# A change to a kernel

A Trainium2 kernel in raw Bass. Each change is traced through the code before it is run; then its result is given, and at the end why.

## The inputs

From the reference program:

~~~python
D_MODEL = 1024
BATCH = 1
SEQ = 512
DEPTH = 1
N_MIXERS = 2
N_META = 16
FOX_HEADS = 16
FOX_HEAD_DIM = D_MODEL // FOX_HEADS
FOX_Q_BLOCK = 128
HGRN_EXPAND = 128
HGRN_HEADS = D_MODEL // HGRN_EXPAND
HGRN_DK = HGRN_EXPAND
HGRN_DV = D_MODEL // HGRN_HEADS
HGRN_CHUNK = 64
FFN_HIDDEN = -(-8 * D_MODEL // (3 * 256)) * 256
N_FOX = (DEPTH + N_MIXERS - 1) // N_MIXERS
N_HGRN = DEPTH // N_MIXERS
EPS = 1e-6
CHUNK = 64
D_CONV = D_MODEL
CONV_K = 31
SSM_EXPAND = 2
D_INNER = SSM_EXPAND * D_MODEL
SSM_HEADDIM = 64
SSM_HEADS = D_INNER // SSM_HEADDIM
SSM_GROUPS = 4
SSM_HPG = SSM_HEADS // SSM_GROUPS
SSM_STATE = 128
SSM_CONV_K = 4
N_BRANCHES = 2
IN_GLU = 2 * D_CONV
IN_Z = D_INNER
IN_XBC = D_INNER + 2 * SSM_GROUPS * SSM_STATE
IN_DT = SSM_HEADS
IN_GATE = N_BRANCHES * D_MODEL
D_IN_PROJ = IN_GLU + IN_Z + IN_XBC + IN_DT + IN_GATE
MOE_GROUPS = 8
MOE_EXPERTS_PER_GROUP = 8
N_EXPERTS = MOE_GROUPS * MOE_EXPERTS_PER_GROUP
MOE_TOP_K = 2
D_FF_EXPERT = D_MODEL // 2
def setup_inputs(seed=0):
    out = dict(first_inputs(seed))
    for name, value in second_inputs(seed + 1).items():
        if name != "x":
            out[name + "_2"] = value
    return out
def setup_inputs(seed=0):
    import zlib
    import numpy as np
    out = dict(_drawn_inputs(seed))
    spreads = {}
    factors = {'attn_norm': 6.557,
     'ffn_norm': 3.544,
     'fox_q_norm': 8.0,
     'fox_k_norm': 8.0,
     'b_ada_2': 2.958,
     'norm1_g_2': 7.913,
     'cv_dw_b_2': 8.0,
     'cv_ln_g_2': 8.0,
     'cv_ln_b_2': 8.0,
     'ssm_conv_b_2': 8.0,
     'd_skip_2': 168.803,
     'ssm_norm_g_2': 8.0,
     'norm2_g_2': 6.317,
     'b_grp_2': 8.0,
     'b_er_2': 8.0,
     'final_g_2': 23.86}
    for name, (base, spread) in spreads.items():
        noise = np.random.default_rng([zlib.crc32(name.encode()), seed]).standard_normal(out[name].shape)
        drawn = base * np.exp(spread * noise) if base else spread * noise
        out[name] = jnp.asarray(drawn.astype(out[name].dtype))
    for name, factor in factors.items():
        out[name] = (out[name] * factor).astype(out[name].dtype)
    return out
~~~

## The kernel

This version passes the check below. Parts that the changes do not touch are left out, as marked.

~~~python
from collections import namedtuple
from contextlib import ExitStack
import numpy as np
import concourse.bass as bass
from concourse import mybir
F32 = mybir.dt.float32
U32 = mybir.dt.uint32
I32 = mybir.dt.int32
F32R = mybir.dt.float32r
ALU = mybir.AluOpType
ACT = mybir.ActivationFunctionType
AX = mybir.AxisListType.X
T = 512
NM = 16
L = T + NM
# ... lines 16 to 23 left out
CONST_COLS = [("ident", 128), ("ones", 128), ("bones", 128), ("ustrict", 128), ("cmask", 128), ("smask", 128),
              ("iota8", 8), ("iota64", 64), ("tok", 4), ("eps", 1), ("sel4", 1), ("sel16", 16), ("half", 1), ("val", 8), ("one_eps", 2), ("eps2", 1), ("zero", 8)]
PARAM_COLS = [("attn_norm", 8), ("ffn_norm", 8), ("final_norm", 8), ("qg", 1), ("kg", 1), ("bf", 1), ("norm1", 8),
# ... lines 27 to 36 left out
PO, PN = offsets(PARAM_COLS)
# ... lines 38 to 41 left out
DMA_SEMS = ["const", "in0", "in1", "in2", "in3", "param", "ol", "c_d", "nck0", "nck1", "w0", "w1", "w2", "w3", "m0", "m1", "m2", "m3", "m4",
            "spill", "sgs0", "sgs1", "yspill", "ysp0", "ysp1", "y01", "ymix", "sgb", "x2b", "rw", "n2d0", "n2d1", "scat",
            "xg0", "xg1", "yo0", "yo1", "g2", "g2b", "acs_d", "ab0", "ab1", "ab2", "out"]
SEMS = ["sq", "sq_used", "dg", "lo_p", "lo_d", "hn", "hnm", "hn_hi", "sc", "gr_hi", "gr_lo", "gr_used",
        "nsq", "nrm", "lp_d", "lp_a", "cscan", "nckm", "qk", "sdone", "pmax", "pexp", "prec", "pnorm", "pv", "o_hi", "o_lo",
        "fn", "fn_hi", "hid_hi", "hid_lo", "x2", "n1", "n1_hi", "uzero", "cv", "xbc", "bc", "alog", "acs",
        "tk_d", "tk2", "cvc", "cvn", "cv_s", "cv_hi", "xs", "cb", "mrel", "mexp", "mm", "xd", "yg", "yl",
        "y_hi", "mx", "x2r", "m_hi", "m_lo", "n2s", "n2", "rt_d", "rt_a", "wk", "ohs", "kp", "ovi", "slot", "list", "asn",
        "xt", "sl", "ht", "fc_a", "fc_d", "res", "dve_c"]
LOOP_SEMS = ["load", "gather", "xt", "xtc", "h", "hc", "ht", "silu", "mul", "y", "yc", "store", "next", "end", "pad"]
Use = namedtuple("Use", "bank n full free ap")
# ... lines 53 to 55 left out
class Banks:
    def __init__(self, ps, full, free):
        self.ps, self.full, self.free = ps, full, free
        self.turn, self.count, self.uses = 0, [0] * 8, {}
    def take(self, *key, bank=None, skip=()):
        if bank is None:
            while self.turn % 8 in skip:
                self.turn += 1
            bank = self.turn % 8
            self.turn += 1
        assert key not in self.uses, key
        self.uses[key] = Use(bank, self.count[bank], self.full[bank], self.free[bank], self.ps[:, bank, :])
        self.count[bank] += 1
# ... lines 69 to 73 left out
    def wait_ge(self, sem, value):
        if self.seen.get(id(sem), 0) < value:
            self.seen[id(sem)] = value
            self.engine.wait_ge(sem, value)
class Count:
    def __init__(self, sem):
        self.sem, self.n = sem, 0
    def next(self):
        self.n += 1
        return self.sem
def norm_at(stage, j):
    if stage == "k":
        return (j - 5 if j > 4 else None), (j - 4 if j >= 4 else None)
    if stage == "v":
        return (3 + j if j < 5 else None), (4 + j if j < 4 else None)
    if stage == "q":
        return (6 + j if j >= 2 else None), (7 + j if j >= 1 else None)
    return 14 + j, (15 if j == 0 else None)
def conv_tiles(q):
    out = [(what, nt) for nt in (2 * q, 2 * q + 1) for what in ("ua", "ub")]
    return out + [(what, nt) for what in ("xbc", "cg") for nt in (2 * q, 2 * q + 1)]
def state_tiles():
    out = [("xbc", 8 + j) for j in range(4)]
    for g in range(4):
        z = [("z", 4 * g + i) for i in range(4)]
        x = [("xbc", 12 + 4 * g + j) for j in range(4)] if g < 3 else [("eg", nt) for nt in range(NG, 8)]
        out += z[0:3] + x[0:2] + z[3:4] + x[2:4]
    return out
def bank_table(ps):
    t = ps.take
    def ada(n):
        t("ada", n)
        t("adb", n)
    def norm(stage, j, skip=()):
        done = norm_at(stage, j)[0]
        if done is not None:
            for seg in range(2 if done < 8 else 1):
                t("nm", done, seg, skip=skip)
    t("x")
    t("xq")
    t("xb")
    t("xm")
    for c in range(2):
        if c:
            t("km", c)
        for nt in range(4 * c, 4 * c + 4):
            t("k", nt)
            norm("k", nt)
            if nt == 1:
                t("km", 0)
        t("ks", c)
        ada(c)
    t("f", 0)
    t("f", 1)
    for c in range(2):
        t("vm", c)
        for tt in range(4):
            t("v", c, tt)
        held = {ps("v", c, tt).bank for tt in range(4)}
        for kk in range(4):
            norm("v", 4 * c + kk, held)
        t("vs", c)
        ada(2 + c)
    for nt in range(8):
        t("q", nt)
        norm("q", nt)
        if nt % 4 == 3:
            ada(4 + nt // 4)
    for nt in range(8):
        t("g", nt)
        if nt < 2:
            norm("g", nt)
        if nt == 1:
            ada(6)
    ps.before = list(ps.count)
    for m in range(32 + 3):
        if 2 <= m < 34:
            t("t", m - 2, bank=4)
            t("tm", m - 2, bank=7)
        if m >= 3 and (m - 3) % 4 == 0:
            t("o", (m - 3) // 4, bank=6)
# ... lines 155 to 163 stand in the diff
            t("hg", nt)
            t("hu", nt)
            if nt in (1, 3, 5):
# ... lines 167 to 173 stand in the diff
    taps = {6, 7}
    for q in range(4):
        for what, nt in conv_tiles(q):
            t(what, nt, skip=taps)
        if q == 0:
            t("dt", skip=taps)
        if q == 1:
            t("dtt", skip=taps)
    t("red", skip=taps)
    held = taps | {ps("red").bank}
    for tt in range(4):
        t("bt", tt, skip=held)
    t("eg", 0, skip=held)
    t("acc", skip=held)
    t("eg", 1, skip=held)
    t("sb", skip=held)
    t("eg", 2, skip=held)
    t("sc", skip=held)
    t("eg", 3)
    t("ln")
    t("lnb")
    t("eg", 4)
    t("eg", 5)
    for nt in range(8):
        t("co", nt)
    for j in range(4):
# ... lines 200 to 206 left out
            t("xt", g, c)
        for c in range(3):
            t("st", g, c)
        t("z", p + 2)
        t("yo", p)
        t("yd", p)
        t(*(("xbc", n) if g < 3 else ("eg", NG)))
        if g > 0:
            t("gn", g - 1)
        t("yo", p + 1)
        t("yd", p + 1)
        if g > 0:
            t("gnb", g - 1)
        t(*(("xbc", n + 1) if g < 3 else ("eg", NG + 1)))
        t("z", p + 3)
        t("yo", p + 2)
        t("yd", p + 2)
        if g < 3:
            t("xbc", n + 2)
            t("xbc", n + 3)
        t("yo", p + 3)
        t("yd", p + 3)
    t("gn", 3)
    t("gnb", 3)
    t("rx")
    for nt in range(8):
# ... lines 233 to 239 stand in the diff
    for tt in range(4):
        for half in range(2):
            t("tok", tt, half, "n2")
    for tt in range(4):
        if tt == 2:
            t("pos")
        for half in range(2):
            t("tok", tt, half, "h2", skip={ps("pos").bank} if tt > 1 else ())
    t("list")
    t("ov")
    def gather(q):
        t("mx", q, 0)
        t("mx", q, 1)
    gather(0)
    for n in range(NE + 2):
        if n < NE:
            if n % 2 == 0 and n + 2 < NE:
                gather(n // 2 + 1)
            t("mh", n)
        if 1 <= n <= NE:
            t("mt", n - 1)
        if n >= 2:
            t("my", n - 2)
def weight_table(a, RG, RR, wf, wdt, sem):
    loads, grans, filled = [], [], [0, 0]
    def load(*parts):
# ... lines 266 to 268 left out
        for off, (nk, n), src in parts:
# ... lines 270 to 279 left out
    def rows(w, c0):
# ... lines 281 to 300 left out
    def ada(n):
        ap = load((0, (8, 512), wrows(a["w_ada"], 0, 8, 512 * n, 512)))
        ada_load[n] = (len(loads) - 1, ap.rearrange("p (k n) -> p k n", k=8))
# ... lines 304 to 307 left out
    ada(0)
    rows(fw, 2048)
    ada(1)
    rows(fw, 2560)
    ada(2)
    block(fw, 0)
    ada(3)
    block(fw, 512)
    ada(4)
    block(fw, 3072)
    ada(5)
    block(fw, 3584)
    ada(6)
    block(a["fox_w_out"], 0)
    block(a["fox_w_out"], 512)
    ada(7)
    for k0, n in HALVES:
        for nt in range(k0, k0 + n, 2):
            two(a["ffn_w_in"], 128 * nt, FH + 128 * nt)
            if nt < 8:
                ada(8 + nt // 2)
# ... lines 329 to 332 left out
    for q in range(4):
        for half in range(2):
            tiles(*[at[what] + 128 * nt for what, nt in conv_tiles(q)[4 * half:4 * half + 4]])
# ... lines 336 to 353 left out
    for t, (_, raw) in enumerate(grans):
        _, nk, n = raw.shape
# ... lines 356 to 359 left out
def granule_uses(ps, gr_used):
# ... lines 361 to 367 left out
    for nt in range(8):
        whole("k", nt)
    whole("f", 0)
    for c in range(2):
        for _ in range(3):
# ... lines 373 to 375 left out
        for nt in range(8):
            whole(what, nt)
    for half, (k0, nk) in enumerate(HALVES):
        for nt in range(k0, k0 + nk):
            whole("hg", nt)
            whole("hu", nt)
        for c in range(2):
            for _ in range(4):
                partly()
            for j in range(4):
                whole("fo", half, 4 * c + j)
# ... lines 387 to 391 left out
    for nt in range(NG):
        whole("eg", nt)
    for nt in range(8):
# ... lines 395 to 397 left out
    for c in range(2):
        for _ in range(4):
# ... lines 400 to 402 left out
    for nt in range(8):
        whole("mo", nt)
    return out
def build_program(nc, a):
    with ExitStack() as ctx:
# ... lines 408 to 410 left out
        free = [ctx.enter_context(nc.semaphore(f"free{b}")) for b in range(8)]
# ... lines 412 to 424 left out
        PS = ctx.enter_context(nc.psum_tensor("ps", [128, 8, 512], F32))
        RR = parts["ring_r"]
        PSF = PS[:, :, :].rearrange("p a b -> p (a b)")
        ps = Banks(PS, full, free)
# ... lines 429 to 435 left out
        def pc(name, k):
            at, _ = PO[name]
            return PR[:, at + k:at + k + 1]
# ... lines 439 to 452 left out
        last_gran = {ld: t for t, (ld, _) in enumerate(grans)}
        TMP = [SCR[:, 0:528], SCR[:, 528:1056]]
# ... lines 455 to 458 left out
        hT = view(0, 8, L)
        hnH, hnL = parts_at(4224, 8), parts_at(25984, 8)
        hnm = cols(CBM[:, 0:256], 8)
        kT, v = view(8448, 8, L), view(13696, 4, D)
        vm = view(31184, 1, D)[0:NM, 0, :]
        qT, gT = view(17792, 8, T), view(21888, 8, T)
        oH, oL = parts_at(8448, 8)[:, :, 0:T], parts_at(17792, 8)
        FL = view(30656, 4, L)[0:16]
# ... lines 467 to 470 left out
        PTM = [view(6832 + 256 * i, 2, 128)[0:NM] for i in range(2)]
# ... lines 472 to 495 left out
        ymix2, x2b, y01, SG = view(24576, 8, T), view(0, 8, T), view(8192, 8, T), view(20480, 8, T)
# ... lines 497 to 499 left out
        n2 = view(27648, 8, T)
# ... lines 501 to 544 left out
        for i, (name, nk) in enumerate([("x", 8), ("fn", 8), ("fin", 16), ("ln", 8)] + [(("gn", g), 4) for g in range(4)] + [("n2", 8)]):
            sums[name] = (at, at - i)
            at += nk
        diags = {name: i + 2 for i, name in enumerate(["x", "fn", "fin", "ln", ("gn", 0), ("gn", 1), ("gn", 2), ("gn", 3), "rx", "n2"])}
        on_dve = {"x": (0, 1, 3, 5, 7), "fn": (1, 3, 5, 7), "n1": tuple(range(8)), "ln": (1, 3, 5, 7), "y": tuple(range(1, 16, 2))}
        lows, n_lows = {}, {"lo_p": 0, "lo_d": 0}
        for name, nk in (("x", 8), ("fn", 8), ("n1", 8), ("ln", 8), ("y", 16)):
# ... lines 552 to 555 left out
        def released(i):
# ... lines 557 to 565 left out
            n = [n for n, (ld, _) in ada_load.items() if ld == i][0]
            return [(ps("ada", n).full, ps("ada", n).n + 1)]
# ... lines 568 to 575 left out
        before9 = [[ld.value for ld in loads if ld.slot is s] for _, s in ring9]
# ... lines 577 to 590 left out
        XF = Split(fH, fL, lambda k: lows["fn", k])
        XH = [Split(hidH, hidL, lambda k, k0=k0: (sem["hid_lo"], k0 + k + 1)) for k0, _ in HALVES]
# ... lines 593 to 598 left out
        def pe(e):
# ... lines 600 to 620 left out
            def pair(uses, X, k0=0, first=True, last=True):
                gs = [granule() for _ in uses]
# ... lines 623 to 626 left out
                for k in range(nk):
                    w.wait_ge(*X.ready(k0 + k))
                    for use, (_, wh, wl) in zip(uses, gs):
# ... lines 630 to 634 left out
            def filler(out, n):
                for _ in range(n):
# ... lines 637 to 644 left out
            def sum_row(name, j, nk, off=0):
                rows0, _ = sums[name]
                u = ps(*name) if type(name) is tuple else ps(name)
                w.wait_ge(sem["sq"], rows0 + j + 1)
                if j == 0:
                    w.wait_ge(u.free, u.n)
                    if name == "x":
                        w.wait_ge(ps("xq").free, ps("xq").n)
                for tt in range(4):
                    rows = TMP[j % 2][:, off + 128 * tt:off + 128 * tt + 128]
                    out, by = u.ap[:, tt:tt + 1], ones[:, 0:1]
                    if name == "fin":
                        both = u.ap[:, 0:8].rearrange("p (s t) -> p t s", s=2)[:, tt, :]
                        out, by = (both, C("one_eps")) if j % 2 == 0 else (u.ap[:, 4 + tt:5 + tt], by)
                    m = e.matmul(out, rows, by, start=j == 0 and tt == 0, stop=False)
                if name == "x":
                    m = e.matmul(ps("xq").ap[0:NM, 0:1], TMP[j % 2][:, 0:NM], ones[:, 0:1], start=j == 0, stop=j == nk - 1)
                    if j == nk - 1:
                        m.then_inc(ps("xq").full, 1)
                if j == nk - 1:
                    n = 8 if name == "fin" else 4
                    m = e.matmul(u.ap[:, 0:n], ones[0:1, :], C("zero", 0, 1)[:, 0:n], start=False, stop=True)
                m.then_inc(u.full if j == nk - 1 else sem["sq_used"], 1)
            def sum_rows(name, nk, off=0):
                for j in range(nk):
                    sum_row(name, j, nk, off)
# ... lines 671 to 675 left out
            def ada(n):
                u, u2 = ps("ada", n), ps("adb", n)
                i, aw = ada_load[n]
                w.wait_ge(loads[i].slot, loads[i].value)
                w.wait_ge(sem["sc"], 1)
                w.wait_ge(u.free, u.n)
                for k in range(8):
                    g = k % 4
                    m = e.matmul(u.ap[32 * g:32 * g + 32], SC[:, k:k + 1].broadcast_to([128, 32]), aw[:, k, :], start=k < 4, stop=k >= 4)
                m.then_inc(u.full, 1)
                w.wait_ge(u.free, u.n + 1)
                w.wait_ge(u2.free, u2.n)
                for j in range(4):
                    m = e.matmul(u2.ap[:, j:j + 1], ADAP[:, j * 128:(j + 1) * 128], C("sel4"), start=True, stop=True)
                m.then_inc(u2.full, 1)
# ... lines 691 to 707 left out
            sum_rows("x", 8, NM)
# ... lines 709 to 711 left out
            e.matmul(u.ap[:, 0:NM], ones[0:NM, :], RST[0:NM, T:L], start=True, stop=True).then_inc(u.full, 1)
            fill(5, "k", 0)
            pair([ps("k", 0), ps("k", 1)], XN)
            for c in range(2):
# ... lines 716 to 725 left out
                ada(c)
# ... lines 727 to 730 left out
            for k in range(8):
                m = e.matmul(u.ap[0:16, :NM], wf[:, k, :], hnm[:, k, 0:NM], start=k == 0, stop=k == 7)
            m.then_inc(u.full, 1)
            for c in range(2):
                ld = grans[9 + 4 * c][0]
                meta(ps("vm", c), ld, RG[:, (ld % 2) * WC:(ld % 2 + 1) * WC].rearrange("p (k n) -> p k n", k=8))
                for kk in range(4):
                    _, wh, wl = granule()
# ... lines 739 to 757 left out
                ada(2 + c)
            for nt in range(8):
                whole("q", nt, X=XN)
                head_norm("q", nt)
                if nt % 4 == 3:
                    ada(4 + nt // 4)
            for nt in range(8):
# ... lines 765 to 767 left out
                if nt == 1:
                    ada(6)
            def scores(m):
                i, qt = divmod(m, 4)
                ln = NM + 128 * (qt + 1)
# ... lines 773 to 783 left out
            def transposes(m):
# ... lines 785 to 787 left out
                for hh in range(2):
                    for j in range(m % 4 + 1):
                        ins = e.transpose(PS[:, 4 + hh, j * 128:(j + 1) * 128], PB[m % 3][hh][:, NM + 128 * j:NM + 128 * (j + 1)], ident)
# ... lines 791 to 793 left out
                for hh in range(2):
                    ins = e.transpose(u.ap[0:NM, hh * 128:(hh + 1) * 128], PB[m % 3][hh][:, 0:NM], ident)
# ... lines 796 to 800 left out
                    w.wait_ge(u.free, u.n)
                for ut in (ps("t", m), ps("tm", m)):
                    w.wait_ge(ut.free, ut.n + 1)
                if m == 0:
                    w.wait_ge(ps("vs", 1).free, ps("vs", 1).n + 1)
                    for tt in range(4):
                        w.wait_ge(ps("v", 1, tt).free, ps("v", 1, tt).n + 1)
                for j in range(-1, qt + 1):
                    for hh in range(2):
                        h = 2 * i + hh
                        out = u.ap[64 * hh:64 * hh + 64, qt * 128:(qt + 1) * 128]
                        if j < 0:
                            ins = e.matmul(out, vm[:, 64 * h:64 * h + 64], PTM[m % 2][:, hh, :], start=True, stop=False)
                        else:
                            ins = e.matmul(out, v[:, j, 64 * h:64 * h + 64], PT[m % 2][:, hh, j * 128:(j + 1) * 128], start=False, stop=j == qt)
                ins.then_inc(pv_done(m)[0], 1)
            for b in range(8):
                w.wait_ge(free[b], ps.before[b])
            for m in range(32 + 3):
                if m < 32:
                    scores(m)
                    filler(PS[64:128, 7, 0:256], (2, 0, 0, 1)[m % 4])
                if 2 <= m < 34:
                    transposes(m - 2)
                if m >= 3:
                    values(m - 3)
            for nt in range(8):
# ... lines 828 to 834 stand in the diff
            pair([ps("hg", 0), ps("hu", 0)], XF)
            for half, (k0, nk) in enumerate(HALVES):
                for nt in range(k0, k0 + nk):
                    if nt > 0:
                        whole("hg", nt, X=XF)
                        whole("hu", nt, X=XF)
                    if nt in (1, 3, 5):
                        ada(9 + nt // 2)
                for c in range(2):
                    for r in (0, 8):
# ... lines 845 to 851 stand in the diff
            def conv_sum(k):
                u = ps("red")
                w.wait_ge(sem["cv"], k + 1)
                if k == 0:
                    w.wait_ge(u.free, u.n)
                m = e.matmul(u.ap, ones, cv[:, k, :], start=k == 0, stop=k == 7)
                if k == 7:
                    m.then_inc(u.full, 1)
            pair([ps(*key) for key in conv_tiles(0)[0:2]], X1)
            for q in range(4):
                for key in conv_tiles(q)[0 if q else 2:]:
                    whole(*key, X=X1)
                if q == 0:
                    whole("dt", X=X1, m=32)
                if q == 1:
                    ud, u = ps("dt"), ps("dtt")
                    w.wait_ge(ud.free, ud.n + 1)
                    w.wait_ge(u.free, u.n)
                    for c in range(4):
                        m = e.transpose(u.ap[:, c * 32:c * 32 + 32], dtT[:, c * 128:(c + 1) * 128], C("ident", 0, 32)[:, 0:32])
                    m.then_inc(u.full, 1)
            for tt in range(4):
                u = ps("bt", tt)
                w.wait_ge(u.free, u.n)
                w.wait_ge(sem["bc"], 4)
                for g in range(4):
                    m = e.transpose(u.ap[:, g * 128:(g + 1) * 128], Bf[:, g, tt * 128:(tt + 1) * 128], ident)
# ... lines 879 to 905 left out
            sum_rows("ln", 8)
# ... lines 907 to 933 left out
            def group_sum(g):
                for k in range(4):
                    sum_row(("gn", g), k, 4)
# ... lines 937 to 961 left out
                whole("z", 4 * g + 2, X=X1)
                pair_b(g, 0)
                n = 12 + 4 * g
                whole(*(("xbc", n) if g < 3 else ("eg", NG)), X=X1)
                if g > 0:
                    group_sum(g - 1)
                pair_b(g, 1)
                if g > 0:
                    spread(("gn", g - 1), "gnb", g - 1)
                whole(*(("xbc", n + 1) if g < 3 else ("eg", NG + 1)), X=X1)
                whole("z", 4 * g + 3, X=X1)
                pair_b(g, 2)
                if g < 3:
                    for j in range(2, 4):
                        whole("xbc", n + j, X=X1)
                pair_b(g, 3)
            group_sum(3)
            fill(2, "gnb", 3)
            spread(("gn", 3), "gnb", 3)
            spread("rx", "rx")
            fill(4, "so", 0)
            pair([ps("so", 0), ps("so", 1)], XY[1], last=False)
            for c in range(2):
                for r in (1, 0):
                    for j in range(2 if (c, r) == (0, 1) else 0, 4):
                        u = ps("so", 4 * c + j)
# ... lines 988 to 994 stand in the diff
            w.wait_ge(sem["rw"], 16)
            w.wait_ge(u.free, u.n)
            for k in range(8):
                w.wait_ge(sem["n2"], k + 1)
                m = e.matmul(u.ap[0:72], RW[:, k, :], n2[:, k, :], start=k == 0, stop=k == 7)
            m.then_inc(u.full, 1)
            u, u2 = ps("lg"), ps("lgt")
            w.wait_ge(u.free, u.n + 1)
            w.wait_ge(u2.free, u2.n)
            for tt in range(4):
                m = e.transpose(u2.ap[:, 128 * tt:128 * tt + 72], LGT[:, tt * 128:(tt + 1) * 128], C("ident", 0, 72)[:, 0:72])
            m.then_inc(u2.full, 1)
            def by_token(tt, what, src):
                for half in range(2):
                    u = ps("tok", tt, half, what)
                    w.wait_ge(u.free, u.n)
                    for j in range(4):
                        m = e.transpose(u.ap[:, j * 128:(j + 1) * 128], src[:, 4 * half + j, tt * 128:(tt + 1) * 128], ident)
                    m.then_inc(u.full, 1)
            for tt in range(4):
                by_token(tt, "n2", n2)
            by_token(0, "h2", x2b)
            by_token(1, "h2", x2b)
            u = ps("pos")
            w.wait_ge(sem["ohs"], 1)
            w.wait_ge(u.free, u.n)
# ... lines 1021 to 1023 left out
            by_token(2, "h2", x2b)
            by_token(3, "h2", x2b)
# ... lines 1026 to 1037 left out
            def rows(q):
                i = q % 2
                w.wait_ge(sem[f"xg{i}"], 16 * (q // 2 + 1))
                for half in range(2):
                    u = ps("mx", q, half)
                    w.wait_ge(u.free, u.n)
                    for j in range(4):
                        k = 4 * half + j
# ... lines 1046 to 1079 left out
            rows(0)
            for n in range(NE + 2):
                if n < NE:
                    if n % 2 == 0 and n + 2 < NE:
                        rows(n // 2 + 1)
# ... lines 1085 to 1124 left out
        def act(e):
# ... lines 1126 to 1146 left out
            def square_row(name, k, src, n, gain=1.0):
                rows0, sums0 = sums[name]
                if k >= 2:
                    w.wait_ge(sem["sq_used"], sums0 + k - 1)
                e.activation(TMP[k % 2][:, :n], src, ACT.Square, scale=gain).then_inc(sem["sq"], 1)
# ... lines 1152 to 1157 left out
            def head_norm(stage, j):
# ... lines 1159 to 1164 left out
                if new is not None:
                    if new < 8:
                        x, n, u = kT[:, new, :], L, ps("k", new)
# ... lines 1168 to 1178 left out
            def ada(n):
                to_adap(ps("ada", n), ps("adb", n))
            e.dma_start(CS[:, :], a["consts"]).then_inc(sem["const"], 16)
            for i in range(4):
                e.dma_start(hT[:, 2 * i:2 * i + 2, :], a["xT"][:, 2 * i:2 * i + 2, :]).then_inc(sem[f"in{i}"], 16)
            e.dma_start(PR[:, :], a["params"]).then_inc(sem["param"], 16)
            for k in range(8):
                w.wait_ge(sem[f"in{k // 2}"], 16)
                square_row("x", k, hT[:, k, :], L)
# ... lines 1188 to 1190 left out
            evict(ST[0:NM, 4:5], u, ACT.Sqrt, src=u.ap[0:NM, 0:1], scale=1.0 / D, bias=C("eps", 0, NM))
            split_to(1)
            for k in range(8):
                w.wait_ge(sem["hn"], k + 1)
                e.activation(hnH[:, k, :], TMP[k % 2][:, NM:L], ACT.Copy).then_inc(sem["hn_hi"], 1)
# ... lines 1196 to 1198 left out
            for c in range(2):
# ... lines 1200 to 1202 left out
                for nt in range(4 * c, 4 * c + 4):
                    next_tile()
                    evict(kT[:, nt, NM:L], ps("k", nt), ACT.Copy)
# ... lines 1206 to 1208 left out
                ada(c)
            next_tile()
            u = ps("f", 0)
            evict(FL[:, 0, NM:L], u, ACT.Identity, src=u.ap[0:16], bias=P("bf", 0, 16))
            u = ps("f", 1)
            evict(FL[:, 0, 0:NM], u, ACT.Identity, src=u.ap[0:16, :NM], bias=P("bf", 0, 16))
            w.wait_ge(sem["lp_d"], 1)
            e.activation(FL[:, 1, :], FL[:, 1, :], ACT.Exp).then_inc(sem["lp_a"], 1)
            for c in range(2):
# ... lines 1218 to 1225 left out
                ada(2 + c)
            for nt in range(8):
# ... lines 1228 to 1230 left out
                if nt % 4 == 3:
                    ada(4 + nt // 4)
            for nt in range(8):
                next_tile()
                evict(gT[:, nt, :], ps("g", nt), ACT.Sigmoid)
                if nt < 2:
                    head_norm("g", nt)
                if nt == 1:
                    ada(6)
            for m in range(32 + 3):
                if m < 32:
                    ln = NM + 128 * (m % 4 + 1)
                    for hh in range(2):
                        pb, n = PB[m % 3][hh][:, :ln], 2 * m + hh
                        w.wait_ge(sem["pmax"], n + 1)
                        e.activation(pb, pb, ACT.Exp, bias=NMX[:, n:n + 1], accum_out=SUM[:, n:n + 1]).then_inc(sem["pexp"], 1)
                if 2 <= m < 34:
                    u = ps("t", m - 2)
                    at = 128 * ((m - 2) % 4 + 1)
                    if m >= 4:
                        w.wait_ge(*pv_done(m - 4))
                    w.wait_ge(u.full, u.n + 1)
                    evict(PT[m % 2][:, :, 0:at], u, ACT.Copy, src=PS[:, 4:6, 0:at])
                    u = ps("tm", m - 2)
                    evict(PTM[m % 2], u, ACT.Copy, src=cols(u.ap[0:NM, 0:256], 2))
                if m >= 3 and (m - 3) % 4 == 3:
                    i = (m - 3) // 4
# ... lines 1258 to 1277 stand in the diff
                    if nt >= 4:
                        w.wait_ge(sem["hid_lo"], nt - 3)
                    evict(HTM[nt % 4], ps("hg", nt), ACT.Silu)
                    next_tile()
                    u = ps("hu", nt)
                    w.wait_ge(u.free, u.n + 1)
                    if nt == HALVES[1][0]:
                        uf = ps("fo", 0, 7)
                        w.wait_ge(uf.full, uf.n + 1)
# ... lines 1287 to 1299 stand in the diff
            w.wait_ge(u.full, u.n + 1)
            e.activation(ST[:, 4:8], u.ap[:, 4:8], ACT.Sqrt, scale=1.0 / D, bias=C("eps2"))
            evict(ST[:, 8:12], u, ACT.Sqrt, src=u.ap[:, 0:4], scale=1.0 / D, bias=C("eps"))
            w.wait_ge(sem["x2"], 8)
            e.dma_start(a["x2_d"], x2).then_inc(sem["spill"], 16)
            for k in range(8):
                w.wait_ge(sem["n1"], k + 1)
                e.activation(n1H[:, k, :], TMP[k % 2][:, :T], ACT.Identity, bias=modcol(0, k)).then_inc(sem["n1_hi"], 1)
            def silu_bc(nt):
                w.wait_ge(sem["xbc"], nt + 1)
                x = (Bf, Cf)[nt // 4][:, nt % 4, :]
                e.activation(x, x, ACT.Silu).then_inc(sem["bc"], 1)
            def raw_xbc(n):
                next_tile()
                evict(RAW[n % 4 if n < 8 else n % 2][:, 3:3 + T], ps("xbc", n), ACT.Copy)
            for q in range(4):
                w.wait_ge(sem["uzero"], 1)
                for nt in (2 * q, 2 * q + 1):
                    next_tile()
                    next_tile()
                    evict(u_rows[:, nt, 30:UW], ps("ua", nt), ACT.Sigmoid)
                if q >= 2:
                    for nt in (2 * q - 4, 2 * q - 3):
                        silu_bc(nt)
                if q == 3:
                    w.wait_ge(sem["lp_d"], 2)
                    e.activation(TK[:, 1, :], TK[:, 1, :], ACT.Exp).then_inc(sem["lp_a"], 1)
# ... lines 1327 to 1359 left out
            for k in range(8):
                w.wait_ge(sem["cvc"], k + 1)
                square_row("ln", k, cv[:, k, :], T)
# ... lines 1363 to 1368 left out
            for k in range(9):
                if k < 8:
                    w.wait_ge(sem["cvn"], k + 1)
                    e.activation(cv[:, k, :], cv[:, k, :], ACT.Silu, scale=pc("lng", k), bias=pc("lnb", k)).then_inc(sem["cv_s"], 1)
# ... lines 1373 to 1403 left out
            def group_norm(g):
                for k in range(4):
                    w.wait_ge(sem["yg"], 4 * g + k + 1)
                    square_row(("gn", g), k, yT[:, (4 * g + k) % 8, :], T)
# ... lines 1408 to 1447 left out
                    silu_x(g + 1, 1)
                    raw_xbc(14 + 4 * g)
                    raw_xbc(15 + 4 * g)
                if 0 < g < 3:
                    store_y(g - 1)
            group_norm(3)
            last = ps("gnb", 3)
            w.wait_ge(sem["yl"], 16)
            w.wait_ge(sem["ysp0"], 16)
            w.wait_ge(sem["ysp1"], 16)
            w.wait_ge(last.full, last.n + 1)
            e.dma_start(y01, a["y01_d"]).then_inc(sem["y01"], 16)
            e.dma_start(ymix2, a["ymix_d"]).then_inc(sem["ymix"], 16)
            e.dma_start(SG[:, 0:NG, :], a["sg_d"][:, 0:NG, :]).then_inc(sem["sgb"], 16)
            e.dma_start(x2b, a["x2_d"]).then_inc(sem["x2b"], 16)
            for k in range(8):
                e.activation(yH[1][:, k, :], yT[:, k, :], ACT.Copy).then_inc(sem["y_hi"], 1)
            w.wait_ge(sem["y01"], 16)
            for k in range(8):
                e.activation(yH[0][:, k, :], y01[:, k, :], ACT.Copy).then_inc(sem["y_hi"], 1)
            for c in range(2):
                for _ in range(8):
                    next_tile()
                for j in range(4):
                    nt = 4 * c + j
                    w.wait_ge(sem["mx"], nt + 1)
# ... lines 1474 to 1483 stand in the diff
                e.activation(n2[:, k, :], n2[:, k, :], ACT.Identity, bias=modcol(3, k)).then_inc(sem["n2"], 1)
            u = ps("lg")
            evict(LGT, u, ACT.Copy, src=u.ap[0:72])
            def by_token(tt, what):
                for half in range(2):
                    u = ps("tok", tt, half, what)
                    if what == "n2":
                        dst = n2t[tt % 2].rearrange("t (k p) -> t p k", k=8)[:, 64 * half:64 * half + 64, :]
                        evict(dst, u, ACT.Copy, src=u.ap.rearrange("t (p k) -> t p k", k=8))
                    else:
                        evict(h2t[:, tt, 512 * half:512 * half + 512], u, ACT.Copy)
            def store_rows(tt):
                u = ps("tok", tt, 1, "n2")
                w.wait_ge(u.free, u.n + 1)
                e.dma_start(a["n2_d"][tt * 128:(tt + 1) * 128, :], n2t[tt % 2]).then_inc(sem[f"n2d{tt % 2}"], 16)
            by_token(0, "n2")
            store_rows(0)
            w.wait_ge(sem["rt_d"], 1)
            e.activation(eg, eg, ACT.Exp).then_inc(sem["rt_a"], 1)
            by_token(1, "n2")
            store_rows(1)
            for tt in (2, 3):
                w.wait_ge(sem[f"n2d{tt % 2}"], 16)
                by_token(tt, "n2")
                store_rows(tt)
            for tt in range(4):
# ... lines 1510 to 1519 left out
            u = ps("adb", 11)
# ... lines 1521 to 1557 left out
        def dve(e):
# ... lines 1559 to 1580 left out
            def head_norm(stage, j):
# ... lines 1582 to 1585 left out
                x, gain, n = (kT[:, i, :], pc("kg", 0), L) if k else (qT[:, i - 8, :], pc("qg", 0), T)
# ... lines 1587 to 1589 left out
            def mod(n):
                u = ps("adb", n)
# ... lines 1592 to 1617 left out
            e.memset(hnm[:, :, NM:32], 0.0).then_inc(d.next(), 1)
# ... lines 1619 to 1622 left out
            e.reciprocal(ST[0:NM, 4:5], ST[0:NM, 4:5]).then_inc(d.next(), 1)
            last()
            diagonal(ST[:, 0:4])
            e.tensor_scalar(RST[0:NM, T:L], C("ident", 0, NM)[:, 0:NM], ST[0:NM, 4:5], None, ALU.mult).then_inc(sem["dg"], 1)
# ... lines 1627 to 1629 left out
            def low_x(k):
                if k in on_dve["x"]:
                    low("x", k, hnL[:, k, :], TMP[k % 2][:, NM:L], hnH[:, k, :], sem["hn_hi"], k + 1)
            for k in range(8):
                if k >= 2:
                    w.wait_ge(*lows["x", k - 2])
                e.scalar_tensor_tensor(TMP[k % 2][:, NM:L], hT[:, k, NM:L], pc("attn_norm", k), ub.ap, ALU.mult, ALU.mult).then_inc(sem["hn"], 1)
                e.scalar_tensor_tensor(hnm[:, k, 0:NM], hT[:, k, 0:NM], pc("attn_norm", k), um.ap[:, 0:NM], ALU.mult, ALU.mult).then_inc(sem["hnm"], 1)
# ... lines 1638 to 1644 left out
            e.tensor_scalar(pc("qg", 0), pc("qg", 0), 0.125, None, ALU.mult).then_inc(d.next(), 1)
            for c in range(2):
# ... lines 1647 to 1650 left out
                e.tensor_copy(kT[:, 4 * c:4 * c + 4, 0:NM], cols(u.ap[:, 0:64], 4)).then_inc(u.free, 1)
# ... lines 1652 to 1659 left out
            e.tensor_tensor_scan(cT, C("ones", 0, 16)[:, 0:1].broadcast_to([16, L]), FL[:, 1, :], 0.0, ALU.mult, ALU.subtract).then_inc(sem["cscan"], 1)
# ... lines 1661 to 1677 left out
            for m in range(32 + 3):
                if m < 32:
                    i, qt = divmod(m, 4)
                    ln = NM + 128 * (qt + 1)
# ... lines 1682 to 1706 left out
            for nt in range(8):
                u = ps("op", nt)
                w.wait_ge(u.full, u.n + 1)
                e.tensor_tensor(hT[:, nt, NM:L], hT[:, nt, NM:L], u.ap, ALU.add).then_inc(u.free, 1)
# ... lines 1711 to 1714 left out
            r = factors(ps("fn"), ub, ST[:, 0:4])
            def low_fn(k):
                if k in on_dve["fn"]:
                    low("fn", k, fL[:, k, :], TMP[k % 2][:, :T], fH[:, k, :], sem["fn_hi"], k + 1)
            for k in range(8):
                if k >= 2:
                    w.wait_ge(*lows["fn", k - 2])
                e.scalar_tensor_tensor(TMP[k % 2][:, :T], hT[:, k, NM:L], pc("ffn_norm", k), r, ALU.mult, ALU.mult).then_inc(sem["fn"], 1)
                if k >= 1:
                    low_fn(k - 1)
            w.wait_ge(sem["fn"], 8)
            e.sem_inc(ub.free, 1)
            low_fn(7)
            for half, (k0, nk) in enumerate(HALVES):
# ... lines 1729 to 1736 left out
                for nt in range(8):
                    u = ps("fo", half, nt)
                    if half == 1:
                        w.wait_ge(ps("fo", 0, nt).free, ps("fo", 0, nt).n + 1)
                    w.wait_ge(u.full, u.n + 1)
                    e.tensor_tensor(hT[:, nt, NM:L], hT[:, nt, NM:L], u.ap, ALU.add).then_inc(u.free, 1)
                    if half == 1:
                        w.wait_ge(u.free, u.n + 1)
                        e.tensor_scalar(x2[:, nt, :], hT[:, nt, NM:L], pc("final_norm", nt), None, ALU.mult).then_inc(sem["x2"], 1)
            u = ps("adb", 3)
# ... lines 1747 to 1752 left out
            r = factors(ps("fin"), ub, ST[:, 4:12])
# ... lines 1754 to 1767 left out
            def short_conv(n, dsts, sums):
                for i in range(4):
                    for j, (dst, acc) in enumerate(zip(dsts, sums)):
                        nt = n + j
                        raw, s0 = RAW[nt % 4 if nt < 8 else nt % 2], PO["scw"][0] + 4 * (16 + nt if nt < 8 else nt - 8)
                        if i == 0:
                            u = ps("xbc", nt)
                            w.wait_ge(u.free, u.n + 1)
                            m = e.tensor_scalar(acc, raw[:, 0:T], PR[:, s0:s0 + 1], pc("scb", 16 + nt if nt < 8 else nt - 8), ALU.mult, ALU.add)
# ... lines 1777 to 1780 left out
            u = ps("fin")
# ... lines 1782 to 1795 left out
            for q in range(4):
# ... lines 1797 to 1804 left out
                for i in range(31):
                    for nt, acc in zip(pair, accs):
                        w0 = PO["cvw"][0] + 31 * nt + i
                        if i == 0:
                            w.wait_ge(ps("ub", nt).free, ps("ub", nt).n + 1)
                            m = e.tensor_scalar(acc, u_rows[:, nt, 0:T], PR[:, w0:w0 + 1], pc("cvb", nt), ALU.mult, ALU.add)
# ... lines 1811 to 1867 left out
            def pair_b(g, i):
# ... lines 1869 to 1879 left out
                e.scalar_tensor_tensor(y, xsf[:, i, :], pc("dsk", p), u2.ap, ALU.mult, ALU.add).then_inc(u2.free, 1)
# ... lines 1881 to 1886 left out
            def group_norm(g):
                ub = ps("gnb", g)
                r = factors(ps("gn", g), ub, ST[:, 0:4])
                for k in range(4):
                    p = 4 * g + k
                    w.wait_ge(sem["yg"], p + 1)
                    e.scalar_tensor_tensor(yT[:, p % 8, :], yT[:, p % 8, :], pc("sng", p), r, ALU.mult, ALU.mult).then_inc(sem["yl"], 1)
# ... lines 1894 to 1897 left out
            def rows(g, j):
# ... lines 1899 to 1911 left out
            rows(0, 0)
            rows(0, 2)
            for g in range(4):
# ... lines 1915 to 1939 left out
                if g < 3:
                    rows(g + 1, 0)
# ... lines 1942 to 1944 left out
                if g < 3:
                    rows(g + 1, 2)
# ... lines 1947 to 1952 left out
            for nt in range(8):
# ... lines 1954 to 1963 left out
                w.wait_ge(sem["x2b"], 16)
                w.wait_ge(ps("rx").full, ps("rx").n + 1)
                e.tensor_tensor(x2b[:, nt, :], x2b[:, nt, :], ps("rx").ap, ALU.mult).then_inc(sem["x2r"], 1)
            w.wait_ge(sem["x2r"], 8)
            e.sem_inc(ps("rx").free, 1)
            for nt in range(8):
                u = ps("mo", nt)
                w.wait_ge(u.full, u.n + 1)
                e.scalar_tensor_tensor(x2b[:, nt, :], u.ap, modcol(2, nt), x2b[:, nt, :], ALU.mult, ALU.add).then_inc(u.free, 1)
# ... lines 1973 to 1976 left out
            r = factors(ps("n2"), ub, ST[:, 0:4])
            for k in range(8):
                u = ps("mo", k)
                w.wait_ge(u.free, u.n + 1)
                e.scalar_tensor_tensor(n2[:, k, :], x2b[:, k, :], SC[:, k:k + 1], r, ALU.mult, ALU.mult).then_inc(sem["n2s"], 1)
# ... lines 1982 to 2052 left out
            e.scalar_tensor_tensor(YF, u.ap[:, 0:NE], C("half"), EMPTY, ALU.add, ALU.add).then_inc(d.next(), 1)
# ... lines 2054 to 2117 left out
            def rows(q):
# ... lines 2119 to 2122 left out
                for half in range(2):
                    u = ps("mx", q, half)
                    w.wait_ge(u.full, u.n + 1)
                    e.tensor_copy(XT[i][:, 4 * half:4 * half + 4, :], cols(u.ap, 4)).then_inc(u.free, 1)
            rows(0)
            for n in range(NE + 2):
                if n < NE and n % 2 == 0 and n + 2 < NE:
                    rows(n // 2 + 1)
# ... lines 2131 to 2169 left out
        def pool(e):
# ... lines 2171 to 2178 left out
            def tiles(n):
                for _ in range(n):
# ... lines 2181 to 2194 left out
            normed_low("x", 8, lambda k: hnL[:, k, :], lambda k: TMP[k % 2][:, NM:L], lambda k: hnH[:, k, :], sem["hn_hi"])
# ... lines 2196 to 2205 left out
            for m in range(32 + 3):
                if 1 <= m < 33:
                    ln = NM + 128 * ((m - 1) % 4 + 1)
# ... lines 2209 to 2218 left out
            normed_low("fn", 8, lambda k: fL[:, k, :], lambda k: TMP[k % 2][:, :T], lambda k: fH[:, k, :], sem["fn_hi"])
# ... lines 2220 to 2237 left out
            def rows(q):
# ... lines 2239 to 2252 left out
            for tt in range(4):
                for half in range(2):
                    for what in ("n2", "h2"):
                        u = ps("tok", tt, half, what)
                        w.wait_ge(u.full, u.n + 1)
            rows(0)
            rows(1)
            for n in range(NE + 2):
                if n % 2 == 0 and n + 4 < NE:
                    rows(n // 2 + 2)
# ... lines 2263 to 2279 left out
        def sp(e):
# ... lines 2281 to 2284 left out
            def spread(p):
# ... lines 2286 to 2296 left out
                rows = a["acs_d"].rearrange("(o h) n -> o h n", o=1)
                e.dma_start(MB[p % 3], rows[:, 2 * p:2 * p + 2].broadcast_to([128, 2, T])).then_inc(done, 16)
                for hh in range(2):
                    e.dma_start(EB[p % 3][64 * hh:64 * hh + 64, :], a["acs_d"][2 * p + hh:2 * p + hh + 1].broadcast_to([64, T])).then_inc(done, 16)
            for i, ld in enumerate(loads):
# ... lines 2302 to 2309 left out
                if i == 16:
# ... lines 2311 to 2313 left out
                    for p in range(8):
                        if p >= 2:
                            w.wait_ge(sem["sdone"], 4 * (p - 1))
                        for at, c0, n in ((0, 0, 400), (400, NM, T)):
# ... lines 2318 to 2321 left out
            for i, (what, ex) in enumerate(use_order):
                ap, s, _ = matrix(what, ex)
# ... lines 2324 to 2326 left out
                elif i < 9:
                    u = ps("mo", 7)
                    w.wait_ge(u.full, u.n + 1)
                    if i == 8:
                        for half in range(2):
                            for kind in ("n2", "h2"):
                                u = ps("tok", 3, half, kind)
# ... lines 2334 to 2372 left out
def shape_constants():
# ... lines 2374 to 2390 left out
    put("half", np.where(i[:, None] < 64, -1.0, 1023.0))
# ... lines 2392 to 2395 left out
def lay_params(x):
    p = np.zeros((128, PN), np.float32)
    def put(name, v, rows=128):
        at, n = PO[name]
        p[:rows, at:at + n] = v
# ... lines 2401 to 2403 left out
    put("final_norm", col(x["final_norm"]))
# ... lines 2405 to 2425 left out
def arrays(x):
    xt = np.concatenate([x["meta_tokens"], x["x"][0]], axis=0)
    return {
        "consts": shape_constants(),
        "params": lay_params(x),
        "xT": np.ascontiguousarray(xt.T.reshape(8, 128, L).transpose(1, 0, 2)),
# ... lines 2432 to 2437 left out
def declare(nc, arr):
    a = {k: nc.dram_tensor("in_" + k, v.shape, mybir.dt.from_np(v.dtype), kind="ExternalInput").ap() for k, v in arr.items()}
    a["out"] = nc.dram_tensor("out_0", (T, D), F32, kind="ExternalOutput").ap()
    for name, shape, dt in (("c_d", (16, L), F32), ("acs_d", (32, T), F32), ("x2_d", (128, 8, T), F32), ("ymix_d", (128, 8, T), F32), ("y01_d", (128, 8, T), F32), ("sg_d", (128, 8, T), F32), ("n2_d", (T, D), F32), ("g2_d", (1, D), F32),
# ... lines 2442 to 2453 left out
~~~

## The check

Each version is built for the chip and then run in the instruction-level simulator with its race detector on. The run must end, and the outputs must be finite and agree with the reference within bounds. A version can fail by a data race, a semaphore race, a deadlock, NaN or inf, wrong values, a read of memory that it has not written, or a refusal by the build. The simulator fills memory that was never written with NaN and refuses most reads of bytes that still belong to an earlier tile.

## Change 1, to the kernel above

~~~diff
--- before.py
+++ after.py
@@ -155,9 +155,10 @@
     ps.turn = 0
     for nt in range(8):
         t("op", nt)
+        if nt == 2:
+            t("fn")
         if nt % 4 == 3:
             ada(7 + nt // 4)
-    t("fn")
     t("fnb")
     for half, (k0, nk) in enumerate(HALVES):
         for nt in range(k0, k0 + nk):
@@ -167,7 +168,8 @@
                 ada(9 + nt // 2)
         for nt in range(8):
             t("fo", half, nt)
-    t("fin")
+            if half == 1 and nt == 4:
+                t("fin")
     t("finb")
     for j in range(2):
         t("taps", j, bank=6 + j)
@@ -233,7 +235,8 @@
         t("so", nt, skip={ps("rx").bank})
     for nt in range(8):
         t("mo", nt)
-    t("n2")
+        if nt == 2:
+            t("n2")
     t("n2b")
     t("lg")
     t("lgt")
@@ -828,7 +831,10 @@
                 whole("op", nt, X=XO)
                 if nt % 4 == 3:
                     ada(7 + nt // 4)
-            sum_rows("fn", 8)
+                if nt >= 2:
+                    sum_row("fn", nt - 2, 8)
+            sum_row("fn", 6, 8)
+            sum_row("fn", 7, 8)
             fill(2, "fnb")
             spread("fn", "fnb")
             fill(4, "hg", 0)
@@ -845,7 +851,13 @@
                         for j in range(4):
                             u = ps("fo", half, 4 * c + j)
                             tile(u.ap, XH[half], u, k0=r, first=r == 0, last=r == 8)
-            sum_rows("fin", 16)
+                            i = 8 * c + r // 2 + j
+                            rows = {9: 0, 10: 1, 11: 2, 12: 3, 14: 4, 15: 5}
+                            if half == 1 and i in rows:
+                                sum_row("fin", 2 * rows[i], 16)
+                                sum_row("fin", 2 * rows[i] + 1, 16)
+            for j in range(12, 16):
+                sum_row("fin", j, 16)
             fill(2, "finb")
             spread("fin", "finb")
             fill(4, *conv_tiles(0)[0])
@@ -988,7 +1000,10 @@
                         tile(u.ap, XY[r], u, first=r == 1, last=r == 0)
             for nt in range(8):
                 whole("mo", nt, X=XM)
-            sum_rows("n2", 8)
+                if nt >= 2:
+                    sum_row("n2", nt - 2, 8)
+            sum_row("n2", 6, 8)
+            sum_row("n2", 7, 8)
             fill(2, "n2b")
             spread("n2", "n2b")
             u = ps("lg")
@@ -1258,20 +1273,24 @@
                     u = ps("o", i)
                     w.wait_ge(u.free, u.n + 1)
                     e.activation(oH[:, i, :], gT[:, i, :], ACT.Copy).then_inc(sem["o_hi"], 1)
+            def square_after(u, name, k, src):
+                w.wait_ge(u.free, u.n + 1)
+                square_row(name, k, src, T)
             for nt in range(8):
                 next_tile()
                 if nt % 4 == 3:
                     ada(7 + nt // 4)
-            def hidden_rows(name, src, u_of):
-                for k in range(8):
-                    u = u_of(k)
-                    w.wait_ge(u.free, u.n + 1)
-                    square_row(name, k, src(k), T)
-            hidden_rows("fn", lambda k: hT[:, k, NM:L], lambda k: ps("op", k))
+                if nt >= 2:
+                    square_after(ps("op", nt - 2), "fn", nt - 2, hT[:, nt - 2, NM:L])
+            for k in (6, 7):
+                square_after(ps("op", k), "fn", k, hT[:, k, NM:L])
             root(ps("fn"), "fn", D)
             for k in range(8):
                 w.wait_ge(sem["fn"], k + 1)
                 e.activation(fH[:, k, :], TMP[k % 2][:, :T], ACT.Copy).then_inc(sem["fn_hi"], 1)
+            def squares_fin(k):
+                square_after(ps("fo", 1, k), "fin", 2 * k, hT[:, k, NM:L])
+                square_row("fin", 2 * k + 1, hT[:, k, NM:L], T, pc("final_norm", k))
             for half, (k0, nk) in enumerate(HALVES):
                 for nt in range(k0, k0 + nk):
                     next_tile()
@@ -1287,13 +1306,12 @@
                     e.activation(hidH[:, nt - k0, :], HTM[nt % 4], ACT.Copy).then_inc(sem["hid_hi"], 1)
                     if nt in (1, 3, 5):
                         ada(9 + nt // 2)
-                for _ in range(16):
+                for i in range(16):
                     next_tile()
-            for k in range(8):
-                u = ps("fo", 1, k)
-                w.wait_ge(u.free, u.n + 1)
-                square_row("fin", 2 * k, hT[:, k, NM:L], T)
-                square_row("fin", 2 * k + 1, hT[:, k, NM:L], T, pc("final_norm", k))
+                    if half == 1 and i in (8, 9, 10, 11, 14):
+                        squares_fin(min(i - 8, 4))
+            for k in (5, 6, 7):
+                squares_fin(k)
             e.activation(ST[:, 12:13], C("eps"), ACT.Sqrt)
             u = ps("fin")
             w.wait_ge(sem["dg"], diags["fin"] - 1)
@@ -1474,10 +1492,10 @@
                     e.activation(mH[:, nt, :], ymix2[:, nt, :], ACT.Copy).then_inc(sem["m_hi"], 1)
             for nt in range(8):
                 next_tile()
-            for k in range(8):
-                u = ps("mo", k)
-                w.wait_ge(u.free, u.n + 1)
-                square_row("n2", k, x2b[:, k, :], T)
+                if nt >= 2:
+                    square_after(ps("mo", nt - 2), "n2", nt - 2, x2b[:, nt - 2, :])
+            for k in (6, 7):
+                square_after(ps("mo", k), "n2", k, x2b[:, k, :])
             root(ps("n2"), "n2", D)
             for k in range(8):
                 w.wait_ge(sem["n2s"], k + 1)
~~~

### Trace

1. The hunks in order.
- Bank table, `op` stage: `t("fn")` moves from after the loop to after `op 2`. This shifts the banks of `op 3` onward and of `ada 7` and `ada 8`.
- Bank table, `fo` stage: `t("fin")` moves to after `fo(1,4)`.
- Bank table, `mo` stage: `t("n2")` moves to after `mo 2`.
- PE, `op`: `sum_row("fn", nt - 2, 8)` now runs inside the loop, after `ada(7 + nt // 4)`, with rows 6 and 7 after the loop.
- PE, `fo`: `fin` rows are placed at tiles 9, 10, 11, 12, 14 and 15 of half 1, with rows 12 to 15 after them.
- PE, `mo`: `n2` rows run two tiles behind, inside the loop.
- ACT, `op`: `square_after` replaces `hidden_rows`, and the squares run inside the loop after `ada`.
- ACT, `fo`: `squares_fin` runs at i = 8, 9, 10, 11 and 14, then for k = 5, 6, 7.
- ACT, `mo`: the squares run two behind, inside the loop.

2. First hunk, banks by hand. `ps.turn = 0` stands just before the loop, and `take` without `skip` uses `bank = self.turn % 8`, then adds one. Each `ada(n)` in the table takes two banks, `ada` then `adb`.
- op 0 gets bank 0, op 1 bank 1, op 2 bank 2, fn bank 3.
- op 3 gets bank 4; then `nt % 4 == 3` gives ada 7 bank 5 and adb 7 bank 6.
- op 4 gets bank 7, op 5 bank 0, op 6 bank 1, op 7 bank 2.
- At nt = 7, ada 8 gets bank 3 and adb 8 bank 4.

So `ada 8` is the next user of the bank that `fn` holds. If `fn` has index c in bank 3, then `ps("ada", 8).n` is c + 1, because `self.count[bank] += 1` runs once between them. In the old table the banks were op 3 bank 3, ada 7 and adb 7 banks 4 and 5, op 4 to op 7 banks 6, 7, 0 and 1, ada 8 and adb 8 banks 2 and 3, and fn bank 4; there `fn` came after `ada 8`.

3. Is the `fn` sum finished before PE reaches `ada(8)`? PE issue order in the loop body is `whole("op", nt, X=XO)`, then `if nt % 4 == 3: ada(7 + nt // 4)`, then `if nt >= 2: sum_row("fn", nt - 2, 8)`.
- nt = 2: op 2, then row 0 of fn, which waits `u.free >= c` on bank 3 and `sq` for that row.
- nt = 3: op 3, ada 7, row 1.
- nt = 6: op 6, row 4.
- nt = 7: op 7, ada 8, and only then row 5. Rows 6 and 7 follow the loop.

At `ada(8)` only rows 0 to 4 have been issued. `sum_row` increments `u.full` only for `j == nk - 1`, that is row 7; earlier rows increment `sq_used`.

4. What does `ada(8)` wait for? Its lines include `w.wait_ge(sem["sc"], 1)` and `w.wait_ge(u.free, u.n)`, with u on bank 3. The value is c + 1, one above the wait in row 0 of fn, so the `seen` test does not drop it. It is met once every earlier use of bank 3, `fn` included, has been given back.

5. Who can give `fn` back? On ACT that is `root(ps("fn"), "fn", D)`, whose body is left out. The comparable `fin` code waits `w.wait_ge(u.full, u.n + 1)` before reading and frees through `evict`. Two printed orders settle the matter without the body.
- ACT program order: `root` stands after the whole nt loop, and at nt = 7 that loop runs `ada(8)`, that is `to_adap(ps("ada", 8), ps("adb", 8))`, which consumes the bank that PE's `ada(8)` has to fill.
- The sum itself: a release of `fn` follows its `full`, which comes from row 7, and row 7 is behind `ada(8)` on PE.

DVE's `factors(ps("fn"), ub, ST[:, 0:4])` takes the result of that same sum and also follows it. The Trainium skill's page on PSUM says that matmuls start and complete in program order, and the wait stands ahead of them in PE's stream, so rows 5 to 7 cannot slip past it.

The cycle is: PE `ada(8)` needs `fn` freed; `fn` freed needs row 7; row 7 is issued after `ada(8)`. ACT meanwhile stops in its own `ada(8)`. No schedule breaks it.

6. Could the run stop sooner, at rows 0 to 4? PE at nt = 2 waits for the square of k = 0. ACT at nt = 2 runs `square_after(ps("op", 0), ...)`, which waits for DVE's add of op 0; op 0 was finished by PE at nt = 0. Row k ≥ 2 waits `sq_used >= sums0 + k - 1`, that is row k - 2, which PE sums at op k. ACT has done `next_tile` for that tile already. At nt = 3 ada 7 sits on banks 5 and 6, not held by fn. These trips proceed, so nt = 7 is reached.

7. `fin` hunk. After fin come fo(1,5), fo(1,6), fo(1,7) and finb, four takes on, so the bank of fin is not reused while it is open.
- PE tile index is i = 8c + r // 2 + j: c = 1 gives 8 to 11 for r = 0 and 12 to 15 for r = 8.
- ACT at i = 8 squares k = 0; fo(1,0) ends at tile 4. PE takes rows 0, 1 at i = 9.
- ACT at i = 9 does rows 2, 3; row 3 needs two rows used, given by PE at 9. PE takes them at 10.
- ACT at i = 11 does k = 3, rows 6, 7; row 7 needs six used, given by PE at 11. PE takes rows 6, 7 at 12.
- ACT at i = 14: `min(14 - 8, 4)` is 4; fo(1,4) ends at tile 12. PE takes rows 8, 9 at 14.
- PE at 15 takes rows 10, 11, from `squares_fin(5)` after ACT's loop; fo(1,5) ends at 13. Rows 12 to 15 follow.

All 16 rows are summed once, in order. No cycle here.

8. `n2` hunk. After n2 come mo 3 to mo 7 (five takes), n2b and lg; lgt is the eighth and shares the bank of n2. PE issues `lgt` after row 7 of n2 and after `spread("n2", "n2b")`, so the pattern of step 3 does not recur. On ACT, mo k is squared after `u.free >= u.n + 1`, which DVE's write of `x2b[:, nt, :]` increments. That closes the read.

9. Other accesses of the `op` hunk: `hT[:, nt - 2, NM:L]` is read after op's `free`, incremented by DVE's `tensor_tensor` into that row. Which other user of `TMP` is live during the op stage is in omitted lines; nothing printed makes that a fault.

10. Weighing. The fault of steps 2 to 5 is certain on every schedule: eight takes separate `fn` from `ada 8`, `ada(8)` precedes rows 5 to 7 on PE, and it waits for the bank that those rows must complete. The `fin` and `n2` moves hold up. The forecast is a stop in the `op` stage at nt = 7, PE on `free[3]` and ACT on the full of ada 8, before any output is written.

Verdict before the run: it deadlocks (chance of passing: 3 in 100).

### Result

The version deadlocked.

~~~text
DeadlockException: Deadlock detected!
simulate(): machine quiescent with 51 timeline(s) still parked — deadlock:
  core 0 I-11538: parked on SemWait { wait: SyncWait { sync_type: semaphore, id: 239, ant_name: Some("full3"), wait_mode: sem_ge_imm, wait_value: Some(13), wait_reg: None }, receive_overhead_ns: 8 }
  core 0 I-125: parked on SemWait { wait: SyncWait { sync_type: semaphore, id: 154, ant_name: Some("gr_lo"), wait_mode: sem_ge_imm, wait_value: Some(45), wait_reg: None }, receive_overhead_ns: 0 }
  core 0 I-13712: parked on SemWait { wait: SyncWait { sync_type: semaphore, id: 240, ant_name: Some("full4"), wait_mode: sem_ge_imm, wait_value: Some(45), wait_reg: None }, receive_overhead_ns: 7 }
  core 0 I-16194: parked on SemWait { wait: SyncWait { sync_type: semaphore, id: 172, ant_name: Some("fn_hi"), wait_mode: sem_ge_imm, wait_value: Some(1), wait_reg: None }, receive_overhead_ns: 35 }
[cut]
~~~

## Trying a fix

Steps 2 to 5 found it: `full3` >= 13 is likely ACT awaiting `ada 8`, `full4` >= 45 likely DVE awaiting `adb 8`; PE's `free3` line is cut or unlisted. `fn` needs a bank untouched until row 7: taken after `adb 7`, it gets bank 6.

~~~diff
--- before.py
+++ after.py
@@ -156,8 +156,8 @@
     for nt in range(8):
         t("op", nt)
-        if nt == 2:
-            t("fn")
         if nt % 4 == 3:
             ada(7 + nt // 4)
+        if nt == 3:
+            t("fn")
     t("fnb")
     for half, (k0, nk) in enumerate(HALVES):
~~~

Op 3, ada 7 and adb 7 return to banks 3, 4 and 5, `fn` takes 6, and op 4 through adb 8 stay on 7, 0, 1, 2, 3, 4. Row 0 is issued before the table position of `fn`, but nothing between uses bank 6. `hg 0` reuses it after `spread`. Later banks keep their turns. The risk is in left-out users of `TMP` and in the untested `fin` and `n2` moves. Chance of passing: 84 in 100.

The patched version passed the check.

The run confirms that the cycle is gone and that no second fault stopped this version in the simulator; it was not run on a chip. The patch cures the fault. It moves only the place of `fn` in the bank table; rows 0 to 5 are still issued inside the loop and rows 6 and 7 after it, as in change 1. It relies on nothing taking bank 6 between row 0 at nt = 2 and `fn`'s later place in the table. The `fin` and `n2` hunks passed as part of this version; neither was run alone.

## Why change 1 failed

A wait that counts the release of an earlier use of a bank must not stand in PE's stream ahead of the matmul whose completion that release needs. Here the wait in `ada(8)` stood ahead of row 7 of `fn`. This rule comes from the code: `w.wait_ge(u.free, u.n)` counts every earlier use of the bank.

Before the change `t("fn")` and `sum_rows("fn", 8)` both stood after the whole `op` loop, so `ada(8)` came before `fn` in both orders. By the code the same semaphore waits would hang a chip too (not run).

The trace in hindsight. Step 5 decided it, with the bank numbers of step 2 and the issue order of step 3. Step 10 miscounts: seven takes stand between `fn` and `ada 8`, which is itself the eighth. The body of `root` and the body of ACT's `to_adap` were left out; step 5 got round that by ACT's printed order and by row 7, so the cycle does not hang on the unseen lines. The patched version keeps the `fin` and `n2` moves of steps 7 and 8, and its pass agrees with them in the simulator. The doubt in step 9 about other users of `TMP` is likewise answered there only, not for a chip.

To carry over. When an accumulation is opened early in a rotating bank table and its last matmul is issued later, count the takes until its bank comes round, and check that the next user's PE wait is not issued ahead of that last matmul.
